# A change to a kernel

A Trainium2 kernel in raw Bass. Each change is traced through the code before it is run; then its result is given, and at the end why.

## The inputs

From the reference program:

~~~python
D_MODEL = 1024
BATCH = 1
SEQ = 1024
DEPTH = 1
EPS = 1e-6
A_WIDTH = 768
A_GROUPS = 4
A_GROUP_DIM = A_WIDTH // A_GROUPS
CHUNK = 128
B_PATTERNS = ((128, 1), (512, 4), (2048, 16))
B_GROUPS = len(B_PATTERNS)
B_HEADS_PER_GROUP = 4
B_HEADS = B_GROUPS * B_HEADS_PER_GROUP
B_HEAD_DIM = 64
B_QKV_WIDTH = B_HEADS * B_HEAD_DIM
B_OUT_WIDTH = B_HEADS_PER_GROUP * B_HEAD_DIM
BLOCK = 128
MEM_LEN = 256
M_HEADS = 4
M_HEAD_DIM = 128
M_WIDTH = M_HEADS * M_HEAD_DIM
N_BRANCHES = 3
REL_BUCKETS = 32
REL_MAX_DISTANCE = 2048
IN_SIZES = (A_WIDTH, A_WIDTH, A_WIDTH,
            B_QKV_WIDTH, B_QKV_WIDTH, B_QKV_WIDTH, B_OUT_WIDTH,
            M_WIDTH, M_WIDTH,
            N_BRANCHES * D_MODEL)
IN_TOTAL = sum(IN_SIZES)
_first_inputs = first_inputs
_narrow_inputs = first_inputs
SSM_GROUP = 16
SSM_GROUPS = D_MODEL // 64
SSM_WIDTH = SSM_GROUPS * SSM_GROUP
SSM_STATE = 64
DIFF_HEADS = D_MODEL // 256
DIFF_HEAD_DIM = 64
SWA_Q_HEADS = D_MODEL // 256
WINDOW = 128
def setup_inputs(seed=0):
    out = dict(first_inputs(seed))
    for name, value in second_inputs(seed + 1).items():
        if name != "x":
            out[name + "_2"] = value
    return out
def setup_inputs(seed=0):
    import zlib
    import numpy as np
    out = dict(_drawn_inputs(seed))
    spreads = {}
    factors = {'norm_gain_2': 4.228,
     'ssm_lam_re_2': 64.0,
     'ssm_lam_im_2': 13.908,
     'ssm_log_step_2': 4.008,
     'ssm_b_re_2': 3.707,
     'ssm_b_im_2': 34.595,
     'ssm_c_re_2': 3.7,
     'ssm_c_im_2': 30.508,
     'ssm_d_2': 3.159,
     'glu_w_2': 3.814,
     'glu_b_2': 8.0,
     'diff_subln_2': 8.0,
     'swa_sinks_2': 64.0}
    for name, (base, spread) in spreads.items():
        noise = np.random.default_rng([zlib.crc32(name.encode()), seed]).standard_normal(out[name].shape)
        drawn = base * np.exp(spread * noise) if base else spread * noise
        out[name] = __import__('jax').numpy.asarray(drawn.astype(out[name].dtype))
    for name, factor in factors.items():
        out[name] = (out[name] * factor).astype(out[name].dtype)
    return out
~~~

## The kernel

This version passes the check below. Parts that the changes do not touch are left out, as marked.

~~~python
import math
from contextlib import ExitStack
import numpy as np
import concourse.bass as bass
from concourse import mybir
ALU = mybir.AluOpType
ACT = mybir.ActivationFunctionType
AX_X = mybir.AxisListType.X
F32 = mybir.dt.float32
I32 = mybir.dt.int32
F32R = mybir.dt.float32r
P = 128
D = 1024
S = 1024
KT = D // P
TT = S // P
# ... lines 17 to 20 left out
A_WIDTH = 768
# ... lines 22 to 27 left out
        self.nc, self.stack = nc, stack
        self.psum = stack.enter_context(nc.psum_tensor("psum", [P, 8, HALF], F32))
        self.names, self.sems = 0, []
    def sb(self, stack, name, shape, dt=F32):
        self.names += 1
        return stack.enter_context(self.nc.sbuf_tensor(f"{name}_{self.names}", shape, dt))
    def sem(self, name):
        self.names += 1
        self.sems.append(self.nc.alloc_semaphore(f"{name}_{self.names}"))
        return self.sems[-1]
# ... lines 38 to 41 left out
def bank(core, first, count=2):
    return core.psum[:, first:first + count, :].rearrange("p a b -> p (a b)")
HI, LO = 0, 1
PASSES = ((LO, HI), (HI, LO), (HI, HI))
def product(pe, out, lhs, rhs, tiles, depth=KT):
# ... lines 47 to 63 left out
class SplitTiles:
    def __init__(self, core, stack, tiles, double=()):
        self.tiles, self.double = tiles, double
# ... lines 67 to 69 left out
        self.loaded = core.sem("w_loaded")
        self.high = core.sem("w_high")
        self.low = core.sem("w_low")
        self.ahead = False
# ... lines 74 to 79 left out
    def load(self, sp, group=0):
# ... lines 81 to 108 left out
    def ahead_load(self, sp):
        self.ahead = True
        self.load_tile(sp, self.tiles[0][1](0))
    def ahead_high(self, act):
        self.split_high(act, 0, 0)
    def ahead_low(self, dve):
        self.split_low(dve, 0, 0)
# ... lines 116 to 119 left out
class SplitMatrix:
    def __init__(self, core, stack, weights, ncols):
        self.weights, self.ncols = weights, ncols
        self.raw = core.sb(stack, "w_raw", [P, 2, ncols])
        self.parts = core.sb(stack, "w_parts", [P, 2, KT, ncols], F32R)
        self.loaded = [core.sem("w_loaded") for _ in range(2)]
        self.high = core.sem("w_high")
        self.low = core.sem("w_low")
        self.ahead = False
    def ahead_load(self, sp):
        self.load(sp)
        self.ahead = True
    def ahead_high(self, act):
        self.split_high(act, True)
    def ahead_low(self, dve):
        self.split_low(dve, True)
    def load(self, sp):
        if self.ahead:
            return
        for k in range(KT):
            if k >= 2:
                sp.wait_ge(self.low, k - 1)
            sp.dma_start(self.raw[:, k % 2, :], self.weights[:, k, :]).then_inc(self.loaded[k % 2], 16)
    def split_high(self, act, ahead=False):
        if self.ahead and not ahead:
            return
        for k in range(KT):
            act.wait_ge(self.loaded[k % 2], 16 * (k // 2 + 1))
            act.copy(self.parts[:, HI, k, :], self.raw[:, k % 2, :]).then_inc(self.high, 1)
    def split_low(self, dve, ahead=False):
        if self.ahead and not ahead:
            return
        for k in range(KT):
            dve.wait_ge(self.high, k + 1)
            dve.tensor_tensor(self.parts[:, LO, k, :], self.raw[:, k % 2, :],
                              self.parts[:, HI, k, :].bitcast(F32), ALU.subtract).then_inc(self.low, 1)
    def products(self, pe, first, outs, lhs, c0s, width):
        for k in range(KT):
            if first:
                pe.wait_ge(self.low, k + 1)
# ... lines 160 to 164 left out
def stage_constants(core, const_dram, cols_dram, const, cols):
    nc = core.nc
    loaded = core.sem("const_loaded")
    with nc.Block(no_gpsimd_drain=True) as block:
        @block.sync
        def _(sp):
            sp.dma_start(const[:, :], const_dram).then_inc(loaded, 16)
            sp.dma_start(cols[:, :], cols_dram).then_inc(loaded, 16)
            sp.wait_ge(loaded, 32)
        @block.vector
        def _(dve):
            dve.wait_ge(loaded, 32)
            for name, factor in (("bqk", 64 ** -0.5), ("mq", 128 ** -0.5)):
                a, b = COL[name][0], COL[name][0] + (6 if name == "bqk" else 4)
                dve.tensor_scalar(cols[:, a:b], cols[:, a:b], factor, None, ALU.mult)
def stage_norm_transpose(core, tiles, src, gain, shift, dst, ident, eps, from_sbuf=False, ahead=None, room=None):
    nc = core.nc
    with ExitStack() as stack:
        xin = None if from_sbuf else core.sb(stack, "xin", [P, 2, D])
        sq = bank(core, 4)
        if room is None:
            room = core.sb(stack, "xn", [P, 4, D])
        xn = room[:, 0:2, :]
        whole = room[:, 2:4, :].rearrange("p s (k t) -> p s k t", k=KT)
        ssq = core.sb(stack, "ssq", [P, tiles])
        std = core.sb(stack, "std", [P, tiles])
        rstd = core.sb(stack, "rstd", [P, tiles])
        x_loaded = [core.sem("x_loaded") for _ in range(2)]
        summed = core.sem("norm_summed")
        rooted = core.sem("norm_rooted")
        inverted = core.sem("norm_inverted")
        scaled = core.sem("norm_scaled")
# ... lines 197 to 199 left out
        high = core.sem("norm_high")
        low = core.sem("norm_low")
        rows = [(src[:, t, :] if from_sbuf else xin[:, t % 2, :]) for t in range(tiles)]
        with nc.Block(no_gpsimd_drain=True) as block:
            @block.sync
            def _(sp):
                if from_sbuf:
                    if ahead:
                        ahead.ahead_load(sp)
                    return
                for t in range(tiles):
                    if t >= 2:
# ... lines 212 to 219 stand in the diff
            @block.scalar
            def _(act):
                for t in range(tiles):
                    if not from_sbuf:
                        act.wait_ge(x_loaded[t % 2], 16 * (t // 2 + 1))
                    if t >= 1:
                        act.wait_ge(summed, t)
                    act.activation(sq, rows[t], ACT.Square,
                                   accum_out=ssq[:, t:t + 1]).then_inc(summed, 1)
                    act.wait_ge(summed, t + 1)
                    act.activation(std[:, t:t + 1], ssq[:, t:t + 1], ACT.Sqrt,
# ... lines 231 to 250 stand in the diff
                    dve.wait_ge(moved, t + 1)
                    dve.tensor_tensor(part, part, shift.unsqueeze(2).to_broadcast([P, KT, P]),
                                      ALU.add).then_inc(shifted, 1)
            @block.vector
            def _(dve):
                for t in range(tiles):
                    dve.wait_ge(rooted, t + 1)
                    dve.reciprocal(rstd[:, t:t + 1], std[:, t:t + 1]).then_inc(inverted, 1)
                    dve.wait_ge(inverted, t + 1)
                    if t >= 2:
                        dve.wait_ge(turned, t - 1)
                    dve.tensor_scalar(xn[:, t % 2, :], rows[t], rstd[:, t:t + 1], None,
# ... lines 263 to 273 stand in the diff
                    pe.wait_ge(scaled, t + 1)
                    if t >= 2:
                        pe.wait_ge(moved, t - 1)
                    for k in range(KT):
                        last = pe.transpose(bank(core, 2 * (t % 2))[:, k * P:(k + 1) * P],
                                            xn[:, t % 2, k * P:(k + 1) * P], ident)
                    last.then_inc(turned, 1)
def stage_heads(core, n, src, tokens, w, same, scale, norm_col, dst, eps, room=None):
# ... lines 282 to 285 left out
    with ExitStack() as stack:
# ... lines 287 to 290 left out
        sq, rs = room[:, 0, :], room[:, 1, :]
        projected = core.sem("projected")
        squared = core.sem("squared")
        summed = core.sem("summed")
        rooted = core.sem("rooted")
        inverted = core.sem("inverted")
# ... lines 297 to 300 left out
        with nc.Block(no_gpsimd_drain=True) as block:
            @block.sync
            def _(sp):
                w.load(sp)
            @block.tensor
            def _(pe):
                def sum_squares(i, u, second):
                    pe.wait_ge(squared, 2 * i + u)
                    if not second:
                        pe.wait_ge(rooted, 2 * i + (u - 1))
                    for h in halves:
                        last = pe.matmul(sums[:, h], same, sq[:, h], start=True, stop=True)
                    last.then_inc(summed, 1)
# ... lines 314 to 326 left out
            def _(act):
                def tile(i, u, first, last):
                    act.wait_ge(projected, 2 * i + (u + 1))
                    if not (first and u == 0):
                        act.wait_ge(summed, 2 * i + u)
                    act.activation(sq[:, :], dense(u), ACT.Square).then_inc(squared, 1)
                    if not last:
                        w.split_high(act, i + 1, u)
                    act.wait_ge(summed, 2 * i + (u + 1))
                    if not (first and u == 0):
                        act.wait_ge(normed, 2 * i + u)
                    act.activation(rs[:, :], sums, ACT.Sqrt, bias=eps[:, 0:1],
                                   scale=scale).then_inc(rooted, 1)
# ... lines 340 to 342 left out
            def _(dve):
                def tile(i, u, first, last):
                    if not last:
                        w.split_low(dve, i + 1, u)
                    dve.wait_ge(rooted, 2 * i + (u + 1))
                    dve.reciprocal(rs[:, :], rs[:, :]).then_inc(inverted, 1)
                    dve.wait_ge(inverted, 2 * i + (u + 1))
# ... lines 350 to 354 left out
def stage_rows(core, src_units, weights, ncols, ahead=None):
    nc = core.nc
    with ExitStack() as stack:
# ... lines 358 to 360 left out
        with nc.Block(no_gpsimd_drain=True) as block:
            @block.sync
            def _(sp):
                w.load(sp)
                if ahead:
                    ahead.ahead_load(sp)
            @block.tensor
            def _(pe):
                for n, (lhs, c0, width, _) in enumerate(src_units):
                    if n >= 4:
                        pe.wait_ge(kept[n % 2], n // 2 - 1)
                    w.products(pe, n == 0, [bank(core, n % 4, 1)[:, 0:width]], lhs, [c0],
                               width).then_inc(made, 1)
            @block.vector
            def _(dve):
                w.split_low(dve)
                if ahead:
                    ahead.ahead_low(dve)
                for n, (_, _, width, dst) in enumerate(src_units):
                    if n % 2 == 0:
                        dve.wait_ge(made, n + 1)
                        dve.tensor_copy(dst, bank(core, n % 4, 1)[:, 0:width]).then_inc(kept[0], 1)
            @block.scalar
            def _(act):
                w.split_high(act)
                if ahead:
                    ahead.ahead_high(act)
                for n, (_, _, width, dst) in enumerate(src_units):
                    if n % 2 == 1:
                        act.wait_ge(made, n + 1)
                        act.copy(dst, bank(core, n % 4, 1)[:, 0:width]).then_inc(kept[1], 1)
class Features:
    def __init__(self, n, weights, func, dst, scale=1.0, times=None, view=None, save=(), after_save=False):
        self.n, self.weights, self.func, self.dst, self.scale = n, weights, func, dst, scale
        self.times, self.view, self.save, self.after_save = times, view or (lambda a: a), save, after_save
def feature_weights(core, stack, groups, double=()):
    return SplitTiles(core, stack, [(g.n, g.weights) for g in groups], double)
def stage_features(core, src, groups, w=None, ahead=None):
# ... lines 399 to 401 left out
    with ExitStack() as stack:
# ... lines 403 to 409 left out
        with nc.Block(no_gpsimd_drain=True) as block:
            @block.sync
            def _(sp):
# ... lines 413 to 422 left out
                if ahead:
                    ahead.ahead_load(sp)
# ... lines 425 to 435 left out
                    done.then_inc(projected, 1)
                for m, g in enumerate(groups):
                    walk(pe, g.n, project, base[m])
# ... lines 439 to 444 stand in the diff
                    def apply(i, u, first, last):
                        act.wait_ge(projected, 2 * i + (u + 1))
                        if w.more(i, u, last):
# ... lines 448 to 450 left out
                        act.activation(held[:, u, :] if g.times else g.dst(2 * i + (u - base[m])),
                                       g.view(bank(core, 2 * u)), g.func, scale=g.scale).then_inc(mapped, 1)
                    def peeled(i, u, first, last):
# ... lines 454 to 464 stand in the diff
                            w.split_low(dve, i + 1, u)
                        if g.times:
                            j = 2 * i + (u - base[m])
# ... lines 468 to 475 stand in the diff
        hot = core.sb(stack, "onehot", [33, 3, 384])
        rb = core.sb(stack, "rel", [33, 12])
        rows = core.sb(stack, "bias_rows", [4, 3, 384])
        loaded = core.sem("onehot_loaded")
# ... lines 480 to 483 left out
        with nc.Block(no_gpsimd_drain=True) as block:
            @block.sync
            def _(sp):
                sp.dma_start(hot[:, :, :], onehot_dram).then_inc(loaded, 16)
                sp.dma_start(rb[:, :], rel).then_inc(loaded, 16)
                sp.wait_ge(copied, 3)
                sp.dma_start(scratch.rearrange("g h x -> h g x"), rows[:, :, :]).then_inc(saved, 16)
                sp.wait_ge(saved, 16)
                for g in range(3):
                    width = 256 if g < 2 else P
                    src = bass.AP(scratch.tensor, g * 4 * 384, [[1, P], [384, 4], [1, width]])
                    sp.dma_start(back[:, 4 * g:4 * g + 4, 0:width], src).then_inc(spread, 16)
            @block.tensor
            def _(pe):
                pe.wait_ge(loaded, 32)
                for g in range(3):
                    pe.matmul(bank(core, g, 1)[0:4, 0:384], rb[:, 4 * g:4 * g + 4], hot[:, g, :],
                              start=True, stop=True).then_inc(made, 1)
            @block.vector
            def _(dve):
                for g in range(3):
                    dve.wait_ge(made, g + 1)
                    dve.tensor_copy(rows[:, g, :], bank(core, g, 1)[0:4, 0:384]).then_inc(copied, 1)
                dve.wait_ge(spread, 48)
                dve.tensor_copy(table, back[:, 0:8, ::-1])
                dve.tensor_copy(table16, back[:, 8:12, 127::-1])
def stage_attention(core, units, ident, width_max=256):
    nc = core.nc
    n = len(units)
    with ExitStack() as stack:
# ... lines 514 to 516 left out
        low = core.sb(stack, "low", [P, 2, 4])
# ... lines 518 to 529 left out
        stored = core.sem("stored")
# ... lines 531 to 538 left out
        with nc.Block(no_gpsimd_drain=True) as block:
            @block.tensor
            def _(pe):
# ... lines 542 to 562 left out
                def mix(u):
# ... lines 564 to 567 left out
                    if u >= 2:
                        pe.wait_ge(stored, u - 1)
# ... lines 570 to 583 left out
            def _(dve):
# ... lines 585 to 607 left out
                def weights(u):
# ... lines 609 to 733 left out
        with nc.Block(no_gpsimd_drain=True) as block:
# ... lines 735 to 794 left out
            def _(act):
                act.wait_ge(topped, 1)
                act.activation(m, m, ACT.Exp).then_inc(exped, 1)
# ... lines 798 to 803 left out
        sq = bank(core, 4)[:, 0:A_WIDTH]
# ... lines 805 to 812 left out
        rooted = core.sem("values_rooted")
        done = core.sem("values_done")
        chain = core.sem("values_chain")
        with nc.Block(no_gpsimd_drain=True) as block:
            @block.sync
            def _(sp):
                sp.dma_start(wide[:, :, :], wide_dram).then_inc(wide_loaded, 16)
                w.load(sp)
            @block.tensor
            def _(pe):
                for t in range(TT):
                    if t >= 2:
                        pe.wait_ge(mapped, t - 1)
                    w.products(pe, t == 0, [bank(core, 2 * (t % 2) + h, 1)[:, 0:width] for h in range(2)],
                               lambda part, k: src[:, part, k, t * P:(t + 1) * P], [0, width],
                               width).then_inc(made, 1)
# ... lines 829 to 839 left out
                def root(t):
                    act.wait_ge(squared, t + 1)
                    act.activation(rstd[:, t % 2:t % 2 + 1], ssq[:, t % 2:t % 2 + 1], ACT.Sqrt,
                                   bias=eps[:, 0:1], scale=1 / A_WIDTH).then_inc(rooted, 1)
# ... lines 844 to 873 left out
def stage_merge(core, hT, ys, w, gate_tile, proj_tiles, gate_b, mergedT):
    nc = core.nc
    depth = [y[1] for y in ys]
    with ExitStack() as stack:
        wp = core.sb(stack, "w_proj", [P, 2, 6, P])
        gate = core.sb(stack, "gate", [P, 2, S])
        prod = core.sb(stack, "gated", [P, 2, S])
        loaded = [core.sem("merge_loaded") for _ in range(2)]
# ... lines 882 to 884 left out
        summed = core.sem("merge_summed")
# ... lines 886 to 897 left out
        with nc.Block(no_gpsimd_drain=True) as block:
# ... lines 899 to 932 left out
            def _(act):
                def sigmoid(i, n, first, last):
# ... lines 935 to 940 left out
                    act.activation(gate[:, s, :], bank(core, 4 * s), ACT.Sigmoid,
                                   bias=gate_b(b, j)).then_inc(opened, 1)
# ... lines 943 to 945 left out
            def _(dve):
                def gated_sum(i, n, first, last):
# ... lines 948 to 951 left out
                    dst = mergedT[:, j, :] if b == 0 else prod[:, s, :]
                    if b == 1 and not first:
                        dve.wait_ge(summed, 4 * i + 2 * (n // 3))
                    dve.tensor_tensor(dst, bank(core, 4 * s + 2), gate[:, s, :], ALU.mult).then_inc(used, 1)
                    if b > 0:
                        dve.wait_ge(used, u + 1)
                        if b == 2:
                            dve.wait_ge(summed, 4 * i + 2 * (n // 3) + 1)
                        dve.tensor_tensor(mergedT[:, j, :], mergedT[:, j, :], prod[:, s, :],
                                          ALU.add).then_inc(summed, 1)
                w.first_low(dve)
                sixes(dve, gated_sum)
def stage_mix_chunks(core, vv, spatial_dram, spatial_b_dram, yaT, ahead):
    nc = core.nc
    with ExitStack() as stack:
        wT = core.sb(stack, "spatial_w", [P, 4, P])
        bias = core.sb(stack, "spatial_b", [P, 6, P])
        held = core.sb(stack, "spatial_sum", [P, 2, S])
        loaded = core.sem("spatial_loaded")
        masked = core.sem("spatial_masked")
        made = core.sem("spatial_made")
        added = core.sem("spatial_added")
        with nc.Block(no_gpsimd_drain=True) as block:
            @block.sync
            def _(sp):
                sp.dma_start(wT[:, :, :], spatial_dram).then_inc(loaded, 16)
                sp.dma_start(bias[:, :, :], spatial_b_dram).then_inc(loaded, 16)
                ahead.ahead_load(sp)
            @block.scalar
            def _(act):
                ahead.ahead_high(act)
            @block.gpsimd
            def _(pool):
                pool.wait_ge(loaded, 32)
                pool.affine_select(out=wT[:, :, :], in_=wT[:, :, :], compare_op=ALU.is_ge, fill=0.0, base=0,
                                   pattern=[[0, 4], [1, P]], channel_multiplier=-1).then_inc(masked, 1)
            @block.tensor
            def _(pe):
                pe.wait_ge(masked, 1)
                for c in range(6):
                    if c >= 2:
                        pe.wait_ge(added, c - 1)
                    for t in range(TT):
# ... lines 995 to 1001 left out
            def _(dve):
                for c in range(6):
                    s = c % 2
                    dve.wait_ge(made, c + 1)
                    split = lambda a: a.rearrange("p (n t) -> p n t", t=P)
                    dve.tensor_tensor(split(held[:, s, :]), split(bank(core, 2 * s)),
# ... lines 1008 to 1016 stand in the diff
        y = core.sb(stack, "y_parts", [P, 2, 2, KT, P], F32R)
        base = core.sb(stack, "base", [P, 2, D]) if base_tile else None
        base_loaded = [core.sem("base_loaded") for _ in range(2)]
        y_high = core.sem("y_high")
        y_low = core.sem("y_low")
# ... lines 1022 to 1027 stand in the diff
            def _(sp):
                w.load(sp)
                if base_tile:
                    for t in range(TT):
# ... lines 1032 to 1037 stand in the diff
                    pe.wait_ge(y_low, t + 1)
                    if t >= 2:
                        pe.wait_ge(added, t - 1)
                    w.products(pe, t == 0, [bank(core, 2 * (t % 2) + h, 1) for h in range(2)],
                               lambda part, k: y[:, t % 2, part, k, :], [0, HALF], HALF).then_inc(made, 1)
            @block.scalar
            def _(act):
                def split(t):
# ... lines 1046 to 1065 stand in the diff
                        split(t + 2)
                    rows = bank(core, 2 * (t % 2))
                    if base_tile:
                        dve.wait_ge(base_loaded[t % 2], 16 * (t // 2) + 16)
                        dve.tensor_tensor(dst[:, t, :], rows, base[:, t % 2, :], ALU.add).then_inc(added, 1)
                    else:
# ... lines 1072 to 1077 stand in the diff
    with ExitStack() as stack:
        w = core.sb(stack, "ada_w", [P, 2, KT, D])
        wide = core.sb(stack, "cond_wide", [P, KT, P])
        cond = core.sb(stack, "cond", [P, KT])
        loaded = [core.sem("ada_loaded") for _ in range(2)]
# ... lines 1083 to 1086 left out
        with nc.Block(no_gpsimd_drain=True) as block:
            @block.sync
            def _(sp):
                load_beside(sp)
                sp.dma_start(cond[:, :], cond_cols).then_inc(c_loaded, 16)
                sp.dma_start(gate[:, :], gate_b).then_inc(c_loaded, 16)
                for n in range(3):
                    if n == 2:
                        sp.wait_ge(made, 1)
                    sp.dma_start(w[:, n % 2, :, :], ada[:, :, n * D:(n + 1) * D]).then_inc(loaded[n % 2], 16)
                save_beside(sp)
            @block.scalar
            def _(act):
                act.wait_ge(c_loaded, 32)
                act.activation(cond[:, :], cond[:, :], ACT.Silu).then_inc(silued, 1)
                act.wait_ge(silued, 1)
                act.copy(wide[:, :, :], cond[:, :].unsqueeze(2).to_broadcast([P, KT, P])).then_inc(silued, 1)
# ... lines 1104 to 1137 left out
def ssm_matrices_beside(core, stack, prm_dram, bc_dram, const, kept, powers, d_cols):
    nc = core.nc
    N = SSM_GROUPS
# ... lines 1141 to 1146 left out
    whole = core.sb(stack, "ssm_int", [P, N], I32)
# ... lines 1148 to 1151 left out
    loaded = core.sem("ssm_loaded")
# ... lines 1153 to 1272 left out
def stage_ssm_scan(core, matrices, scratch_u, const, ident, G, M_out, c_stack, powers, d_cols, Y):
    nc = core.nc
    N = SSM_GROUPS
# ... lines 1276 to 1294 left out
        with nc.Block(no_gpsimd_drain=True) as block:
            @block.sync
            def _(sp):
                for there, into in matrices:
                    sp.dma_start(into, there).then_inc(matrices_loaded, 16)
                for t in range(8):
                    sp.dma_start(U[N * t:N * t + N, :, :],
                                 scratch_u[:, :, t, :].rearrange("g h c -> h g c")).then_inc(spread, 16)
# ... lines 1303 to 1391 left out
def stage_ssm_output(core, Y, scratch_y, glu_dram, glu_b, yT):
    nc = core.nc
    N = SSM_GROUPS
# ... lines 1395 to 1399 left out
        loaded = core.sem("y_loaded")
# ... lines 1401 to 1404 left out
        with nc.Block(no_gpsimd_drain=True) as block:
            @block.sync
            def _(sp):
                sp.dma_start(w[:, :, :], glu_dram).then_inc(loaded, 16)
                for t in range(8):
                    sp.dma_start(scratch_y[:, :, t, :].rearrange("g h c -> h g c"),
                                 Y[N * t:N * t + N, :, :]).then_inc(saved, 16)
                sp.wait_ge(saved, 128)
                for j in range(2):
                    sp.dma_start(ys[:, j, :], scratch_y[8 * j:8 * j + 8].rearrange("g h t c -> (g h) (t c)"))\
                      .then_inc(loaded, 16)
            @block.scalar
            def _(act):
                act.wait_ge(loaded, 48)
                act.activation(ys[:, :, :], ys[:, :, :], ACT.Gelu_apprx_tanh).then_inc(mapped, 1)
                for m in range(2):
                    act.wait_ge(made, m + 1)
                    act.activation(sig[:, m, :], bank(core, 2 * m), ACT.Sigmoid,
                                   bias=glu_b[:, m:m + 1]).then_inc(opened, 1)
            @block.tensor
            def _(pe):
                pe.wait_ge(mapped, 1)
                for m in range(2):
                    for h in range(2):
                        for k in range(2):
                            last = pe.matmul(bank(core, 2 * m + h, 1), w[:, k, m * P:(m + 1) * P],
                                             ys[:, k, h * HALF:(h + 1) * HALF], start=(k == 0), stop=(k == 1))
                    last.then_inc(made, 1)
            @block.vector
            def _(dve):
                for m in range(2):
                    dve.wait_ge(opened, m + 1)
                    dve.tensor_tensor(sig[:, m, :], ys[:, m, :], sig[:, m, :], ALU.mult).then_inc(gated, 1)
                    dve.wait_ge(gated, m + 1)
                    by_chunk = yT[:, m, :].rearrange("p (c t) -> p c t", t=8)
                    dve.tensor_tensor(by_chunk, by_chunk, sig[:, m, :].rearrange("p (t c) -> p c t", t=8),
                                      ALU.mult)
# ... lines 1442 to 1447 left out
        loaded = core.sem("lam_loaded")
        dotted = core.sem("lam_dotted")
        exped = core.sem("lam_exped")
        with nc.Block(no_gpsimd_drain=True) as block:
            @block.sync
            def _(sp):
                sp.dma_start(rows[:, :, :], lam_dram).then_inc(loaded, 16)
            @block.vector
            def _(dve):
                dve.wait_ge(loaded, 16)
                for i in range(2):
                    dve.tensor_tensor_reduce(prod[:, :], rows[:, 2 * i, :], rows[:, 2 * i + 1, :], 1.0, 0.0,
                                             ALU.mult, ALU.add, dots[:, i:i + 1]).then_inc(dotted, 1)
                    dve.wait_ge(dotted, i + 1)
                dve.wait_ge(exped, 1)
                dve.tensor_tensor(neg_lam[:, :], dots[:, 1:2], dots[:, 0:1], ALU.subtract).then_inc(dotted, 1)
                dve.wait_ge(dotted, 3)
                dve.tensor_scalar(neg_lam[:, :], neg_lam[:, :], -LAM_INIT, None, ALU.add)
            @block.scalar
            def _(act):
                act.wait_ge(dotted, 2)
                act.activation(dots[:, :], dots[:, :], ACT.Exp).then_inc(exped, 1)
def stage_diff_attention(core, qT, kT, v, far_dram, neg_lam, ident, out):
# ... lines 1471 to 1473 left out
    with ExitStack() as stack:
        far = core.sb(stack, "far", [P, D])
        bias = core.sb(stack, "alibi", [P, 2, D])
# ... lines 1477 to 1479 left out
        low = core.sb(stack, "diff_low", [P, 2, 2])
# ... lines 1481 to 1492 left out
        stored = core.sem("diff_stored")
        def place(b):
            return HALF * (b % 2) + P * (b // 2)
        with nc.Block(no_gpsimd_drain=True) as block:
            @block.sync
            def _(sp):
                sp.dma_start(far[:, :], far_dram).then_inc(far_loaded, 16)
# ... lines 1500 to 1541 left out
            def _(dve):
# ... lines 1543 to 1564 left out
                def weights(u):
# ... lines 1566 to 1602 left out
            def _(act):
# ... lines 1604 to 1610 left out
                def exps(u):
# ... lines 1612 to 1617 left out
                    for m in range(2):
                        last = act.activation(p[:, u % 3, m, 0:width], p[:, u % 3, m, 0:width], ACT.Exp,
                                              bias=low[:, s, m:m + 1], accum_out=total[:, s, m:m + 1])
# ... lines 1621 to 1626 left out
def stage_diff_norm(core, o, subln, ident, eps, yT):
    nc = core.nc
    with ExitStack() as stack:
        sq = core.sb(stack, "dn_sq", [P, TT * 512])
# ... lines 1631 to 1633 left out
        rooted = core.sem("dn_rooted")
        chain = core.sem("dn_chain")
        scaled = core.sem("dn_scaled")
# ... lines 1637 to 1639 left out
        with nc.Block(no_gpsimd_drain=True) as block:
            @block.vector
            def _(dve):
                dve.tensor_scalar(sub[:, :], subln, 1.0 - LAM_INIT, None, ALU.mult).then_inc(chain, 1)
                flat = o.rearrange("p t d -> p (t d)")
                dve.tensor_tensor(sq[:, :], flat, flat, ALU.mult).then_inc(chain, 1)
                dve.wait_ge(chain, 2)
                dve.tensor_reduce(r[:, :], heads(sq[:, :]), AX_X, ALU.add).then_inc(squared, 1)
                dve.wait_ge(rooted, 1)
                dve.reciprocal(r[:, :], r[:, :]).then_inc(chain, 1)
                dve.wait_ge(chain, 3)
                for t in range(TT):
                    dve.tensor_tensor(heads(o[:, t, :]), heads(o[:, t, :]),
                                      r[:, 4 * t:4 * t + 4].unsqueeze(2).to_broadcast([P, 4, P]),
                                      ALU.mult).then_inc(scaled, 1)
                for t in range(TT):
                    dve.wait_ge(turned, t + 1)
                    y = yT[:, 2:6, t * P:(t + 1) * P]
# ... lines 1658 to 1660 left out
            def _(act):
                act.wait_ge(squared, 1)
                act.activation(r[:, :], r[:, :], ACT.Sqrt, bias=eps[:, 0:1], scale=1 / P).then_inc(rooted, 1)
            @block.tensor
            def _(pe):
                for t in range(TT):
                    pe.wait_ge(scaled, t + 1)
                    if t >= 4:
                        pe.wait_ge(moved, t - 3)
                    for h in range(4):
                        last = pe.transpose(bank(core, t % 4, 1)[:, h * P:(h + 1) * P],
                                            o[:, t, h * P:(h + 1) * P], ident)
                    last.then_inc(turned, 1)
def stage_swa_tables(core, far_dram, table):
    nc = core.nc
    with ExitStack() as stack:
        far = core.sb(stack, "swa_far", [P, 256])
        loaded = core.sem("swa_far_loaded")
        with nc.Block(no_gpsimd_drain=True) as block:
            @block.sync
            def _(sp):
                sp.dma_start(far[:, :], far_dram).then_inc(loaded, 16)
            @block.vector
            def _(dve):
# ... lines 1685 to 1733 stand in the diff
    col = lambda n: cols[:, COL[n][0]:COL[n][1]]
    by_rows = lambda name: A[name].rearrange("(k p) n -> p k n", p=P)
    with ExitStack() as out_stack:
        mergedT = core.sb(out_stack, "mergedT", [P, KT, S])
        stack = out_stack.enter_context(ExitStack())
        hT = core.sb(stack, "hT", [P, 2, KT, S], F32R)
        x_rows = A["x"].rearrange("b (t p) d -> (b t) p d", p=P)
        w_in = A["w_in"].rearrange("(k p) n -> p k n", p=P)
        ybT = x1[:, 6:8, :]
        def columns(first):
            return lambda j: w_in[:, :, bass.ds(j * P + first, P)]
        with ExitStack() as b_stack:
            oT = x1[:, 0:6, :].rearrange("p (g c) s -> p g c s", g=3)
            maxima = core.sb(b_stack, "maxima", [P, 96])
            sums = core.sb(b_stack, "sums", [P, 96])
            v = mergedT[:, 0:6, :].rearrange("p a b -> p (a b)").rearrange("p (t g d) -> p t g d", t=TT, g=3)
            with ExitStack() as w_stack:
                gate_b = [Features(2, columns(4608), ACT.Silu, lambda j: tile_of(ybT, j))]
                w_z = feature_weights(core, w_stack, gate_b)
                stage_norm_transpose(core, TT, x_rows, col("norm_w"), None, hT, ident, eps, ahead=w_z)
                w_v = SplitMatrix(core, w_stack, w_in[:, :, 3840:4608], 768)
                stage_features(core, hT, gate_b, w_z, ahead=w_v)
                stage_rows(core, [(lambda part, k, g=g, t=t: in_order(hT[:, part, k, :], g, t), 256 * g, 256,
                                   v[:, t, g, :]) for g in range(3) for t in range(TT)], w_v, 768)
            with ExitStack() as qkv_stack:
                qkT = core.sb(qkv_stack, "qkT", [P, 12, S])
                stage_heads(core, 12, hT, S, columns(2304), same64, 1 / 64,
                            lambda j: cols[:, bass.ds(j + COL["bqk"][0], 1)], qkT, eps, room=mergedT[:, 6:8, :])
# ... lines 1762 to 1813 left out
def second_block(core, A, const, cols, x1, out, dbg):
    nc = core.nc
    ident, eps = const[:, 0:128], const[:, 384:385]
    col = lambda n: cols[:, COL[n][0]:COL[n][1]]
    by_rows = lambda name: A[name].rearrange("(k p) n -> p k n", p=P)
    N = SSM_GROUPS
    with ExitStack() as stack:
        gate = core.sb(stack, "x_gate", [P, D])
        yT = core.sb(stack, "yT", [P, KT, S])
# ... lines 1823 to 1825 left out
        gain = core.sb(stack, "gain", [P, KT])
# ... lines 1827 to 1839 left out
        with ExitStack() as h_stack:
# ... lines 1841 to 1847 left out
            groups = [
# ... lines 1849 to 1857 left out
                Features(2, window_q, ACT.Copy, lambda j: tile_of(wqT, j),
                         scale=64 ** -0.5),
# ... lines 1860 to 1870 left out
            for t in range(TT):
                width = 256 if t else P
                rows = [slice(64 * (n // 2), 64 * (n // 2) + 64) for n in range(4)]
                units.append(dict(
# ... lines 1875 to 1877 left out
                    bias=[table[:, n, 256 - width:256] for n in range(4)],
                    values=lambda n, b, t=t: wv[:, t - 1 + b if t else 0, 64 * (n // 2):64 * (n // 2) + 64],
                    out=lambda n, o: o[64 * (n % 2):64 * (n % 2) + 64, (n // 2) * P:(n // 2 + 1) * P],
                    store=(yT[:, 6:8, t * P:(t + 1) * P],
                           lambda b: b[:, 0:256].rearrange("p (h q) -> p h q", h=2))))
            core.clear_semaphores()
            stage_swa_tables(core, A["far_window"], table)
            stage_attention(core, units, ident)
            for c in (0, 256):
                stage_rows(core, [(lambda part, k, t=t: h2T[:, part, k, t * P:(t + 1) * P], 0, 256, v[:, t, c:c + 256])
                                  for t in range(TT)], w_in[:, :, 1536 + c:1792 + c], 256)
        with ExitStack() as d_stack:
            neg_lam = core.sb(d_stack, "neg_lam", [P, 1])
            stage_diff_tables(core, A["lam"], neg_lam)
            o = core.sb(d_stack, "diff_o", [P, TT, 512])
            stage_diff_attention(core, qT, kT, v, A["far"], neg_lam[:, 0:1], ident, o)
            stage_diff_norm(core, o, col("subln"), ident, eps, yT)
        core.clear_semaphores()
        with ExitStack() as s_stack:
# ... lines 1897 to 1901 left out
            stage_ssm_scan(core, matrices, scratch_u, const, ident,
                           G, M_out, c_stack, powers, d_cols, Y)
            stage_ssm_output(core, Y, scratch_y, A["glu_w"].rearrange("(k p) n -> p k n", p=P),
# ... lines 1905 to 1912 stand in the diff
        const = core.sb(stack, "const", [P, CONST_COLS])
        cols = core.sb(stack, "cols", [P, COLS])
        x1 = core.sb(stack, "x1", [P, TT, D])
        stage_constants(core, A["const"], A["cols"], const, cols)
        first_block(core, A, const, cols, x1, dbg)
        if dbg: dbg("x1", x1[:, :, :])
        core.clear_semaphores()
        second_block(core, A, const, cols, x1, out, dbg)
# ... lines 1921 to 1960 left out
    return np.ascontiguousarray(np.stack(stacks, axis=1))
# ... lines 1962 to 1964 left out
    I = {k: np.asarray(v) for k, v in inputs.items()}
# ... lines 1966 to 2019 left out
                def _(sp):
                    sp.dma_start(d, ap).then_inc(s, 16)
                    sp.wait_ge(s, 16)
# ... lines 2023 to 2027 left out
~~~

## The check

Each version is built for the chip and then run in the instruction-level simulator with its race detector on. The run must end, and the outputs must be finite and agree with the reference within bounds. A version can fail by a data race, a semaphore race, a deadlock, NaN or inf, wrong values, a read of memory that it has not written, or a refusal by the build. The simulator fills memory that was never written with NaN and refuses most reads of bytes that still belong to an earlier tile. The race detector takes semaphore waits and drains, with what follows from them, as order. Queue order serves between TensorE's matmuls and transposes, except in the row-tile case below; on another engine it does not order a compute instruction's write after an earlier compute instruction's read, whatever the distance. It also counts as data races, when nothing orders them, two engines on one PSUM bank and 32-partition quadrant, reads included; two matmuls from different row tiles of one tiling mode into one bank and quadrant; and two Pool instructions in which different Q7 cores both read or both write the same 16 partitions, the cores being counted from each operand's start partition. A wait on an engine's compute instruction covers its earlier compute instructions. Most reads of SBUF or PSUM bytes last written under another tensor's name are refused, padding included.

## Change 1, to the kernel above

~~~diff
--- before.py
+++ after.py
@@ -212,8 +212,8 @@
                         sp.wait_ge(scaled, t - 1)
                         sp.wait_ge(summed, t - 1)
                     sp.dma_start(rows[t], src[t]).then_inc(x_loaded[t % 2], 16)
-                if ahead:
-                    ahead.ahead_load(sp)
+                    if ahead and t == 1:
+                        ahead.ahead_load(sp)
             def split(act, t):
                 act.wait_ge(moved if shift is None else shifted, t + 1)
                 act.copy(dst[:, HI, :, t * P:(t + 1) * P], whole[:, t % 2, :, :]).then_inc(high, 1)
@@ -231,20 +231,22 @@
                                    bias=eps[:, 0:1], scale=1.0 / D).then_inc(rooted, 1)
                     if t >= 2:
                         split(act, t - 2)
+                    if ahead and t == 3:
+                        ahead.ahead_high(act)
                 split(act, tiles - 2)
                 split(act, tiles - 1)
-                if ahead:
-                    ahead.ahead_high(act)
-            def lower(dve, t):
-                dve.wait_ge(high, t + 1)
-                dve.tensor_tensor(dst[:, LO, :, t * P:(t + 1) * P], whole[:, t % 2, :, :],
-                                  dst[:, HI, :, t * P:(t + 1) * P].bitcast(F32), ALU.subtract).then_inc(low, 1)
-                dve.wait_ge(low, t + 1)
+            @block.gpsimd
+            def _(pool):
+                for t in range(tiles):
+                    pool.wait_ge(high, t + 1)
+                    pool.tensor_tensor(dst[:, LO, :, t * P:(t + 1) * P], whole[:, t % 2, :, :],
+                                       dst[:, HI, :, t * P:(t + 1) * P].bitcast(F32), ALU.subtract).then_inc(low, 1)
             def move(dve, t):
                 dve.wait_ge(turned, t + 1)
                 part = whole[:, t % 2, :, :]
                 if t >= 2:
-                    lower(dve, t - 2)
+                    dve.wait_ge(high, t - 1)
+                    dve.wait_ge(low, t - 1)
                 dve.tensor_tensor(part, bank(core, 2 * (t % 2)).rearrange("p (k s) -> p k s", k=KT),
                                   gain.unsqueeze(2).to_broadcast([P, KT, P]), ALU.mult).then_inc(moved, 1)
                 if shift is not None:
@@ -263,11 +265,10 @@
                                       ALU.mult).then_inc(scaled, 1)
                     if t >= 1:
                         move(dve, t - 1)
+                    if ahead and t == 4:
+                        ahead.ahead_low(dve)
                 move(dve, tiles - 1)
-                lower(dve, tiles - 2)
-                lower(dve, tiles - 1)
-                if ahead:
-                    ahead.ahead_low(dve)
+                dve.wait_ge(low, tiles)
             @block.tensor
             def _(pe):
                 for t in range(tiles):
@@ -439,6 +440,8 @@
             @block.scalar
             def _(act):
                 w.first_high(act)
+                if ahead:
+                    ahead.ahead_high(act)
                 for m, g in enumerate(groups):
                     if g.after_save:
                         act.wait_ge(saved, 16 * saves)
@@ -454,11 +457,11 @@
                         start = base[m] // 2
                         apply(i, u, not last and isinstance(i, int) and i == start, last)
                     walk(act, g.n, peeled, base[m])
-                if ahead:
-                    ahead.ahead_high(act)
             @block.vector
             def _(dve):
                 w.first_low(dve)
+                if ahead:
+                    ahead.ahead_low(dve)
                 for m, g in enumerate(groups):
                     def gate(i, u, first, last):
                         if w.more(i, u, last):
@@ -468,8 +471,6 @@
                             dve.wait_ge(mapped, 2 * i + (u + 1))
                             dve.tensor_tensor(g.dst(j), g.times(j), held[:, u, :], ALU.mult).then_inc(gated, 1)
                     walk(dve, g.n, gate, base[m])
-                if ahead:
-                    ahead.ahead_low(dve)
 def stage_bias_tables(core, rel, onehot_dram, scratch, back, table, table16):
     nc = core.nc
     with ExitStack() as stack:
@@ -1008,9 +1009,10 @@
                                       bias[:, c, :].unsqueeze(1).to_broadcast([P, TT, P]),
                                       ALU.add).then_inc(added, 1)
                     dve.wait_ge(added, c + 1)
+                    if c == 1:
+                        ahead.ahead_low(dve)
                     dve.tensor_tensor(yaT[:, c, :], yaT[:, c, :], held[:, s, :], ALU.mult)
-                ahead.ahead_low(dve)
-def stage_output(core, yT, weights, base_tile, gate, dst):
+def stage_output(core, yT, weights, base_tile, gate, dst, final=None):
     nc = core.nc
     with ExitStack() as stack:
         w = SplitMatrix(core, stack, weights, D)
@@ -1022,6 +1024,18 @@
         made = core.sem("out_made")
         gated = core.sem("out_gated")
         added = core.sem("out_added")
+        if final:
+            final_gain, eps, out_tiles = final
+            gain = core.sb(stack, "final_gain", [P, D])
+            sq = core.sb(stack, "final_sq", [P, D])
+            rows_out = core.sb(stack, "final_y", [P, 2, D])
+            stat = core.sb(stack, "final_stat", [P, 2, TT])
+            gain_loaded = core.sem("final_gain_loaded")
+            summed = core.sem("final_summed")
+            rooted = core.sem("final_rooted")
+            inverted = core.sem("final_inverted")
+            scaled = core.sem("final_scaled")
+            stored = [core.sem("final_stored") for _ in range(2)]
         tokens = lambda t: yT[:, :, t * P:(t + 1) * P]
         with nc.Block(no_gpsimd_drain=True) as block:
             @block.sync
@@ -1032,6 +1046,13 @@
                         if t >= 2:
                             sp.wait_ge(added, t - 1)
                         sp.dma_start(base[:, t % 2, :], base_tile(t)).then_inc(base_loaded[t % 2], 16)
+                if final:
+                    sp.dma_start(gain[:, :], final_gain).then_inc(gain_loaded, 16)
+                    for t in range(TT):
+                        sp.wait_ge(scaled, t + 1)
+                        sp.dma_start(out_tiles[t], rows_out[:, t % 2, :]).then_inc(stored[t % 2], 16)
+                    for s in stored:
+                        sp.wait_ge(s, 16 * TT // 2)
             @block.tensor
             def _(pe):
                 for t in range(TT):
@@ -1046,20 +1067,45 @@
                     if t >= 2:
                         act.wait_ge(made, t - 1)
                     act.copy(y[:, t % 2, HI, :, :], tokens(t)).then_inc(y_high, 1)
+                def root(t):
+                    act.wait_ge(added, t + 1)
+                    if t >= 1:
+                        act.wait_ge(summed, t)
+                    act.activation(sq[:, :], dst[:, t, :], ACT.Square,
+                                   accum_out=stat[:, 0, t:t + 1]).then_inc(summed, 1)
+                    act.wait_ge(summed, t + 1)
+                    act.activation(stat[:, 1, t:t + 1], stat[:, 0, t:t + 1], ACT.Sqrt, bias=eps[:, 0:1],
+                                   scale=1 / D).then_inc(rooted, 1)
                 split(0)
                 split(1)
                 w.split_high(act)
                 for t in range(2, TT):
                     split(t)
+                    if final:
+                        root(t - 2)
+                if final:
+                    root(TT - 2)
+                    root(TT - 1)
             @block.vector
             def _(dve):
                 def split(t):
                     dve.wait_ge(y_high, t + 1)
                     dve.tensor_tensor(y[:, t % 2, LO, :, :], tokens(t), y[:, t % 2, HI, :, :].bitcast(F32),
                                       ALU.subtract).then_inc(y_low, 1)
+                def scale(t):
+                    dve.wait_ge(rooted, t + 1)
+                    dve.reciprocal(stat[:, 1, t:t + 1], stat[:, 1, t:t + 1]).then_inc(inverted, 1)
+                    dve.wait_ge(inverted, t + 1)
+                    if t >= 2:
+                        dve.wait_ge(stored[t % 2], 16 * (t // 2))
+                    dve.scalar_tensor_tensor(out=rows_out[:, t % 2, :], in0=dst[:, t, :],
+                                             scalar=stat[:, 1, t:t + 1], in1=gain[:, :], op0=ALU.mult,
+                                             op1=ALU.mult).then_inc(scaled, 1)
                 split(0)
                 split(1)
                 w.split_low(dve)
+                if final:
+                    dve.wait_ge(gain_loaded, 16)
                 for t in range(TT):
                     dve.wait_ge(made, t + 1)
                     if t + 2 < TT:
@@ -1072,6 +1118,10 @@
                         dve.tensor_tensor(rows, rows, gate, ALU.mult).then_inc(gated, 1)
                         dve.wait_ge(gated, t + 1)
                         dve.tensor_tensor(dst[:, t, :], rows, dst[:, t, :], ALU.add).then_inc(added, 1)
+                    if final and t >= 1:
+                        scale(t - 1)
+                if final:
+                    scale(TT - 1)
 def stage_modulation(core, cond_cols, ada, ada_b, gate_b, norm_gain, shift, gain, gate, beside):
     nc = core.nc
     load_beside, vector_beside, save_beside = beside
@@ -1685,49 +1735,6 @@
                 dve.wait_ge(loaded, 16)
                 for h in range(4):
                     dve.tensor_scalar(table[:, h, :], far[:, :], 2.0 ** -(1 + h), None, ALU.mult)
-def stage_final_norm(core, x, gain_dram, eps, out_tiles):
-    nc = core.nc
-    with ExitStack() as stack:
-        gain = core.sb(stack, "final_gain", [P, D])
-        sq = core.sb(stack, "final_sq", [P, D])
-        y = core.sb(stack, "final_y", [P, 2, D])
-        r = core.sb(stack, "final_r", [P, 2, TT])
-        loaded = core.sem("final_loaded")
-        summed = core.sem("final_summed")
-        rooted = core.sem("final_rooted")
-        inverted = core.sem("final_inverted")
-        scaled = core.sem("final_scaled")
-        stored = [core.sem("final_stored") for _ in range(2)]
-        with nc.Block(no_gpsimd_drain=True) as block:
-            @block.sync
-            def _(sp):
-                sp.dma_start(gain[:, :], gain_dram).then_inc(loaded, 16)
-                for t in range(TT):
-                    sp.wait_ge(scaled, t + 1)
-                    sp.dma_start(out_tiles[t], y[:, t % 2, :]).then_inc(stored[t % 2], 16)
-                for s in stored:
-                    sp.wait_ge(s, 16 * TT // 2)
-            @block.scalar
-            def _(act):
-                for t in range(TT):
-                    if t >= 1:
-                        act.wait_ge(summed, t)
-                    act.activation(sq[:, :], x[:, t, :], ACT.Square,
-                                   accum_out=r[:, 0, t:t + 1]).then_inc(summed, 1)
-                    act.wait_ge(summed, t + 1)
-                    act.activation(r[:, 1, t:t + 1], r[:, 0, t:t + 1], ACT.Sqrt, bias=eps[:, 0:1],
-                                   scale=1 / D).then_inc(rooted, 1)
-            @block.vector
-            def _(dve):
-                dve.wait_ge(loaded, 16)
-                for t in range(TT):
-                    dve.wait_ge(rooted, t + 1)
-                    dve.reciprocal(r[:, 1, t:t + 1], r[:, 1, t:t + 1]).then_inc(inverted, 1)
-                    dve.wait_ge(inverted, t + 1)
-                    if t >= 2:
-                        dve.wait_ge(stored[t % 2], 16 * (t // 2))
-                    dve.scalar_tensor_tensor(out=y[:, t % 2, :], in0=x[:, t, :], scalar=r[:, 1, t:t + 1],
-                                             in1=gain[:, :], op0=ALU.mult, op1=ALU.mult).then_inc(scaled, 1)
 def first_block(core, A, const, cols, x1, dbg):
     nc = core.nc
     ident, same64, ones, eps = const[:, 0:128], const[:, 128:256], const[:, 256:384], const[:, 384:385]
@@ -1905,8 +1912,8 @@
                              col("glu_b"), yT)
         room_stack.close()
         if dbg: dbg("yT", yT[:, :, :])
-        stage_output(core, yT, by_rows("w_out_2"), None, gate[:, :], x1)
-        stage_final_norm(core, x1, A["final_gain"], eps, out.rearrange("b (t p) d -> (b t) p d", p=P))
+        stage_output(core, yT, by_rows("w_out_2"), None, gate[:, :], x1,
+                     final=(A["final_gain"], eps, out.rearrange("b (t p) d -> (b t) p d", p=P)))
 def layers(nc, A, out, dbg):
     with ExitStack() as stack:
         core = Core(nc, stack)
~~~

### Trace

1. Hunks in order.
 - Norm SP: `ahead_load` moves to just after the t==1 load.
 - Norm ACT and Pool: `ahead_high` moves to t==3. A Pool loop takes over the LO subtract; `low` is now incremented there.
 - Norm DVE: `move` waits `high` and `low` at t-1, `ahead_low` runs at t==4, and the block tail waits `low` at `tiles`.
 - Features: `ahead_high` and `ahead_low` move to just after `first_high` and `first_low`.
 - Mix chunks: `ahead_low` moves to c==1.
 - `stage_output`: an optional `final` adds gain, sq, rows_out, stat and seven semaphores. `stage_final_norm` is deleted and its call folded in.

2. Is the Pool instruction legal? Output `dst[:, LO, ...]` is an SBUF F32R tile. Inputs are `whole` (from `room`, an SBUF buffer) and the HI part bitcast to F32. The Trainium skill's PSUM page bars GpSimd from PSUM, and no operand is there. Every operand starts at partition 0, so each core keeps to its own 16 partitions, and successive t write disjoint 128-column blocks. No Pool instruction reads what another wrote. Legal and unraced within Pool.

3. Does Pool read HI and `whole` too early? `pool.wait_ge(high, t + 1)` follows ACT's `split(t)`, which waited `moved` or `shifted` at t+1. For t=0: DVE move(0) gives moved 1, ACT copies, high becomes 1, Pool runs, low becomes 1. Both inputs are complete.

4. Can DVE overwrite `whole` under its readers? move(2) writes slot 0, after `dve.wait_ge(high, 1)` and `dve.wait_ge(low, 1)`: ACT's read and Pool's read of tile 0 are both done. move(7) waits for 6 on both, so tile 5 in slot 1 is released. The removed `lower` carried the waits high t-1 and low t-1 at the same place, and both remain.

5. The block is built with `no_gpsimd_drain=True`; can Pool outlive it? `dve.wait_ge(low, tiles)` holds DVE until low is 8, and the 8th Pool instruction waited high 8. Both halves of `dst` are finished before DVE leaves.

6. Does the norm ring stall? ACT at t=2 runs split(0), needing moved 1. DVE makes it in its t=1 trip, after rooted 2 and turned 1. In the t=4 trip move(3) needs low 2, hence high 2, hence split(1), which ACT does at its t=3. At that t=3 ACT then enters `ahead_high`, which for w_z is `split_high(act, 0, 0)`, one tile whose load SP issued after the t=1 load. No DVE step is needed for that load, which is a single `load_tile`. DVE's t=4 needs rooted 5, from ACT's next trip, and its `ahead_low` needs the high from t=3. The last trips need moved 7 and 8 and low 6, which move forward likewise.

7. Would a SplitMatrix in that place stall? Its load k=2 waits low 1, DVE would supply that only at t==4, and ACT would be stuck at t==3. The printed call passes `w_z`, made by `feature_weights`, which returns SplitTiles. Other norm calls, and a possible call with fewer than four tiles and an `ahead`, are left out.

8. Features with `ahead=w_v`: ACT, early, waits `loaded[0]` of w_v, so SP must get there. SP calls `ahead_load` after its own loads; gate_b has n=2 and no saves, so only tiles 0 and 1 precede it, and tile 0 was loaded ahead. Lines 413 to 422 are left out. Then loads 0 and 1 go out freely, load 2 waits low 1, ACT copies k=0, DVE subtracts k=0 and low is 1. Through k=7 SP waits low 6. DVE reaches its loop after `first_low`, fed by ACT's `first_high`. PE has no part in this ring. A longer group with an `ahead` could stall SP on a later low, but no such call is printed.

9. Mix chunks: at c==1 DVE waits the ahead `high`. ACT does only `ahead_high` in that block, and SP issues its two constant loads and then `ahead_load` without waiting on DVE's later chunks. PE at c=3 waits added 2, already counted. The yaT multiply still follows `dve.wait_ge(added, c + 1)`. Nothing closes a cycle.

10. `stage_output` order, first trips. ACT at t=2: split(2) after made 1, then root(0) needs added 1. DVE t=0: made 1, split(2) needs y_high 3 (given before root(0)), multiply, add, added 1. DVE t=1: made 2, split(3) needs y_high 4, which ACT gives at t=3 after root(0). Then added 2 and scale(0) on rooted 1. Middle, t=4: split(6) needs y_high 7, at ACT's t=6 after root(3), which needs added 4 from DVE's t=3. Last: root(6) and root(7) need added 7 and 8; scale(6) follows the add for t=7, and scale(7) comes after it. Nothing closes a cycle.

11. Races there. `sq` is rewritten only after `act.wait_ge(summed, t)`. The Sqrt reads `stat[:, 0, t]` after summed t+1. DVE's in-place reciprocal follows rooted t+1 and is itself awaited through `inverted`. DVE reads `dst[:, t, :]` after rooted, which rests on ACT's wait for added t+1, so its own add has landed. Later adds touch other columns of x1. ACT and DVE share no PSUM here, as `sq` is an SBUF tile; PE's banks for t+1 are the other pair, and t+2 waits added t+1.

12. Stores: scale(2) waits stored[0] at 16, and scale(7) stored[1] at 48. Each slot gets four stores, so the ending wait 16 * 8 // 2 = 64 is exact. One increment is in flight per slot: out tile 2 cannot issue before scaled 3, after stored[0] reached 16. The full-count rule of the DMA page is thus respected.

13. Gain: SP issues it after `w.load`, whose last wait is low 6; DVE has issued all eight low subtracts before waiting `gain_loaded`. Output stores begin after that on SP, so scaled 1 is reachable.

14. Space: raw 8 KiB, parts 64, y 16, final buffers 16 plus 64 bytes: about 104. x1 32, yT 32, gate 4 give about 172 KiB, plus constants and hidden small tiles; `room_stack` is closed. The total cannot be fully formed, but the visible margin to 208 is broad. Seven semaphores replace seven. `final` is unpacked before use, and each new tile is written before its first read.

15. Weighing: the riskiest new access is Pool's read of `whole` beside DVE's reuse, closed by `dve.wait_ge(low, t - 1)`; its block tail is closed by `dve.wait_ge(low, tiles)`. The remaining risk is a hidden call whose `ahead` stalls under the earlier placement. The printed lines point to a clean run.

Verdict before the run: it passes the check (chance of passing: 83 in 100).

### Result

The version passed the check.

## Why change 1 passed

A near version failed with a data race:

~~~text
RaceCondition: Single-core race (core 0)
READ(hT_6) without proper synchronization with prior op WRITE(hT_6) which is Pool instruction #12, but this READ is only synchronized with Pool instructions through #11.
Prior Instruction I-174 :  PL TensorTensor wait:S[norm_high_28]>=7 out=[dt.float32r@hT_6_set+8960:[[16384, 128], [1024, 8], [1, 128]]] in=[dt.float32@xn_15_set+2048:[[4096, 128], [1, 1024]], dt.float32@hT_6_set+768:[[16384, 128], [1024, 8], [1, 128]]] op=AluOpType.subtract  update:S[norm_low_29]++1
[cut]
~~~

From that version to this one:

~~~diff
--- before.py
+++ after.py
@@ -269,4 +269,5 @@
                         ahead.ahead_low(dve)
                 move(dve, tiles - 1)
+                dve.wait_ge(low, tiles)
             @block.tensor
             def _(pe):
~~~

The weakest place is the end of the norm block. The LO subtract moved from the vector engine to Pool, the block is built with `no_gpsimd_drain=True`, and the next stage reads `dst` as matmul operands. `dve.wait_ge(low, tiles)` holds the vector engine until all eight Pool subtracts are done. `high` rises once per tile from ACT's copy, and Pool waits for it, so the HI half is covered too.

The near version differs by that one line. Its message names Pool's subtract with `norm_high_28` >= 7: tile 6, at offset 8960 = 8192 + 768, the LO half of `hT_6`. The reader is synchronised only through Pool #11, which is tile 5. That matches the last wait left: `move(7)` runs `dve.wait_ge(low, t - 1)`, that is `low` at 6, covering tiles 0 to 5. Tile 7 would be equally uncovered. The reader is not named; it is likely a TensorE matmul of the following `stage_features`.

The rule comes from the message: a read must be synchronised with Pool instructions through the write, here #12, or a later one. In the kernel before the change, `lower(dve, tiles - 1)` ended with `dve.wait_ge(low, t + 1)`, which gave the same cover. Inside the loop, the reuse of `whole` is kept by the `high` and `low` waits at `t - 1`. How the race would show on a chip is not run.

The trace in hindsight. The forecast was right. Step 5 decided it: it asked whether Pool can outlive a block with `no_gpsimd_drain=True` and closed that with `dve.wait_ge(low, tiles)`, the one line that the near version lacks. Step 4's count for `move(7)`, a wait for 6, also explains why the near version was covered only through tile 5.

One detail of step 7 is false, though the verdict does not rest on it. With rows loaded from DRAM, as in the printed call, a SplitMatrix would hold SP inside `ahead_load` at t==1, on low 1, before it loads x tile 2. ACT would then already be stuck at t==2, on `x_loaded`; only with `from_sbuf` would it reach t==3. 

Step 6 rested on the unprinted body of `load_tile`, step 8 on the left-out lines of `stage_features`, step 14 on a partial space sum. The pass settles these for the calls the kernel makes. Step 7's stall, a SplitMatrix given as `ahead` to the norm stage, is shown by no printed call and was not run.

To carry over. When work moves to Pool in a block built with `no_gpsimd_drain=True`, check that some engine waits for Pool's last increment before the block ends, since slot-reuse waits two tiles back leave the final two tiles uncovered.
